# A change to a kernel

A Trainium2 kernel in raw Bass. Each change is traced through the code before it is run; then its result is given, and at the end why.

## The inputs

From the reference program:

~~~python
D_MODEL = 1024
BATCH = 1
SEQ = 512
DEPTH = 2
N_MIXERS = 2
N_A_LAYERS = (DEPTH + N_MIXERS - 1) // N_MIXERS
N_B_LAYERS = DEPTH // N_MIXERS
D_FF = 4 * D_MODEL
RMS_EPS = 1e-6
ROPE_THETA = 10000.0
N_MOD = 6
D_RNN = 1280
LRU_BLOCKS = 5
LRU_BLOCK = D_RNN // LRU_BLOCKS
CONV_WIDTH = 4
LRU_C = 8.0
N_HEADS = 16
HEAD_DIM = D_MODEL // N_HEADS
KV_DIM = HEAD_DIM
IDX_HEADS = 8
IDX_DIM = 64
TOPK_MAX = 256
Q_BLOCK = 128
B_WIDTHS = (N_HEADS * HEAD_DIM, KV_DIM, KV_DIM, IDX_HEADS * IDX_DIM, IDX_DIM, IDX_HEADS)
B_IN = sum(B_WIDTHS)
B_SPLITS = tuple(int(v) for v in np.cumsum(B_WIDTHS)[:-1])
GRID_W = 64
CTX_LEN = 256
NORM_EPS = 1e-6
GDN_HEADS = 8
GDN_DK = 64
GDN_DV = 64
GDN_CONV = 5
GDN_CHUNK = 64
GDN_QK_W = GDN_HEADS * GDN_DK
GDN_V_W = GDN_HEADS * GDN_DV
MLA_HEADS = 8
MLA_NOPE = 64
MLA_ROPE = 32
MLA_V = 64
MLA_Q_LORA = 256
MLA_KV_LORA = 128
NA_HEADS = 8
NA_DIM = 64
NA_WIN_H = 8
NA_WIN_W = 16
NA_W = NA_HEADS * NA_DIM
GQA_HEADS = 8
GQA_KV_HEADS = 2
def setup_inputs(seed=0):
    out = dict(first_inputs(seed))
    for name, value in second_inputs(seed + 1).items():
        if name != "x":
            out[name + "_2"] = value
    return out
def setup_inputs(seed=0):
    import zlib
    import numpy as np
    out = dict(_drawn_inputs(seed))
    spreads = {}
    factors = {'norm_mix_g': 3.137,
     'norm_ffn_g': 3.414,
     'a_conv_b': 3.861,
     'a_gate_r_b': 8.0,
     'a_gate_i_b': 8.0,
     'b_q_norm_g': 8.0,
     'b_k_norm_g': 8.0,
     'b_mod_2': 6.067,
     'g_pre_mix_2': 5.113,
     'g_post_mix_2': 7.026,
     'g_pre_ffn_2': 4.87,
     'g_post_ffn_2': 21.812,
     'gdn_a_log_2': 3.469,
     'gdn_out_norm_2': 8.0,
     'mla_q_norm_2': 8.0,
     'mla_w_q_up_2': 3.057,
     'mla_kv_norm_2': 8.0,
     'na_rpb_2': 64.0,
     'gqa_q_norm_2': 21.572,
     'gqa_k_norm_2': 8.0}
    for name, (base, spread) in spreads.items():
        noise = np.random.default_rng([zlib.crc32(name.encode()), seed]).standard_normal(out[name].shape)
        drawn = base * np.exp(spread * noise) if base else spread * noise
        out[name] = jnp.asarray(drawn.astype(out[name].dtype))
    for name, factor in factors.items():
        out[name] = (out[name] * factor).astype(out[name].dtype)
    return out
~~~

## The kernel

This version passes the check below. Parts that the changes do not touch are left out, as marked.

~~~python
from contextlib import ExitStack
import numpy as np
import concourse.bass as bass
from concourse import mybir
F32 = mybir.dt.float32
F32R = mybir.dt.float32r
ALU = mybir.AluOpType
ACT = mybir.ActivationFunctionType
AXX = mybir.AxisListType.X
S, C, ST = 512, 256, 768
NEG = -1.0e30
GONE = -3.0e38
# ... lines 13 to 152 left out
    def now(self):
        return self.sem, self.n
# ... lines 155 to 160 left out
    def at(self, *event):
        for s in self.all:
            if event in s.when:
                return s.sem, s.when[event]
        assert Stage.counting, (self.name, event)
        return self.pe.sem, 0
# ... lines 167 to 172 left out
    def wait_ge(self, sem, value):
        if value > self.had.get(id(sem), 0):
            self.e.wait_ge(sem, value)
            self.had[id(sem)] = value
# ... lines 177 to 201 left out
def par(y):
    return slice(64 * y, 64 * y + 64)
# ... lines 204 to 242 left out
class Weights:
# ... lines 244 to 253 left out
    def tile(self, name, k, m, n=1):
        i = self.where[name, k, m]
        p, j = divmod(i, PANEL)
# ... lines 257 to 262 left out
class Modulation:
    count = 0
    def __init__(self, st, jobs, alloc_tiles, d_ada, sems, early=()):
        self.st, self.jobs, self.d_ada, self.sems, self.early = st, jobs, d_ada, sems, early
        self.slots = alloc_tiles(2, 2048)
        self.products = alloc_tiles(1, 1024)[0] if any(len(j[1]) > 1 for j in jobs) else None
# ... lines 269 to 284 left out
    def dve(self, v, at, D):
# ... lines 286 to 289 left out
        j, half = divmod(t, 2)
# ... lines 291 to 293 left out
        for c in range(2):
            x = 2 * half + c
            w = self.slot(t)[:, c * 1024:(c + 1) * 1024]
            for i, (cond, ready) in enumerate(conds):
                v.wait_ge(*ready())
                out, made = (w, []) if i == m - 1 else (self.products, [("products", 2 * t + c)])
                if made and ("products", 2 * t + c - 1) in D.when:
                    v.wait_ge(*self.st.at("products", 2 * t + c - 1))
# ... lines 302 to 306 left out
def program(nc, d_w, d_ada, d_const, d_rope, d_par, d_cond, d_rpb, d_x, d_ctx, d_out):
    with ExitStack() as es:
        with nc.sbuf_tensor("SB", [128, SBW], F32) as SB:
# ... lines 310 to 314 left out
        def alloc(n):
            a = SB[:, pos[0]:pos[0] + n]
            pos[0] += n
            assert pos[0] <= SBW, pos[0]
            return a
        def tiles(n, w):
            a = alloc(n * w)
            return [a[:, i * w:(i + 1) * w] for i in range(n)]
        cst, parm = alloc(NCONST), alloc(NPARAM)
# ... lines 324 to 334 left out
        RX = alloc(ST)
        MOD1 = alloc(96)
        MOD2 = alloc(192)
        SMALL = alloc(380)
# ... lines 339 to 358 left out
        def pairs(n, w):
            width = 3072 if w == ST else 4096
            out = []
            for _ in range(n):
# ... lines 363 to 367 left out
                alloc(2 * w)
# ... lines 369 to 376 left out
        def rounded_tiles(name, n, w, at=None):
            if at is None:
                at = pos[0]
                alloc(n * w)
# ... lines 381 to 386 left out
        def stage(name, at=arena0):
# ... lines 388 to 391 left out
        def after(e, st):
            i = stages.index(st)
# ... lines 394 to 407 left out
        def modulation(st, jobs, early=()):
# ... lines 409 to 426 left out
        def linear(e, st, g0, ring, name, mts, nkt, xs, chunks, ready, m=128, each=None, free=0):
            g = g0
            for i, mt in enumerate(mts):
                if each:
                    each(i)
                for k in range(nkt):
                    t, landed = W.tile(name, k, mt)
                    e.wait_ge(*landed)
                    for c, (lo, n) in enumerate(chunks):
                        if k == 0 and g + c - len(ring) >= free:
# ... lines 437 to 448 left out
        class Halves:
# ... lines 450 to 455 left out
            def group(self, j):
                i = self.first + j * GROUP
                p, o = divmod(i, PANEL)
# ... lines 459 to 471 left out
            def take(self, name, k, m, n=1):
                i = self.of[name, k, m]
                j, x = divmod(i, GROUP)
# ... lines 475 to 478 left out
        class HalvesInPlace(Halves):
            def group(self, j):
                i = self.first + j * GROUP
                p, o = divmod(i, PANEL)
# ... lines 483 to 520 left out
        def linear3(e, st, g0, ring, sp, name, mts, ks, xs, chunks, ready, each=None, free=0):
            g = g0
            for i, mt in enumerate(mts):
                if each:
                    each(i)
                for x, k in enumerate(ks):
# ... lines 527 to 530 left out
                    for c, (lo, n) in enumerate(chunks):
                        if x == 0 and g + c - len(ring) >= free:
# ... lines 533 to 548 left out
        def opening3(e, st, ring, sp, tiles_, nk, xs, chunks, ready, ks=range(16)):
# ... lines 550 to 607 left out
        def rglru(mod):
# ... lines 609 to 618 left out
            silu = alloc(1024)
# ... lines 620 to 827 left out
        def awake(e, count, at):
            for _ in range(count):
                e.mm(at, ident, ident)
        def square_sums_pe(e, P, st, acc, last):
# ... lines 832 to 835 left out
            awake(e, 18, banks[0][:, 0:128])
        def add_square(v, D, st, acc, t, mt, lo=0, n=S):
# ... lines 838 to 862 left out
        def ffn1(i, mod):
# ... lines 864 to 868 left out
            R, acc = tiles(2, S), alloc(ST)
# ... lines 870 to 916 left out
            def act(e):
# ... lines 918 to 930 left out
                for q in quarters:
                    for mt in range(8):
# ... lines 933 to 938 left out
                        elif i == 1:
# ... lines 940 to 1005 left out
        class QueryParts:
            def __init__(self, st, n, nqb, queries, slots, ready):
                self.st, self.n, self.nqb, self.queries, self.slots, self.ready = st, n, nqb, queries, slots, ready
            def act(self, e, A, h):
                if h < self.n:
                    y = par(h % 2)
# ... lines 1012 to 1016 left out
            def dve(self, v, D, h):
                if h < self.n:
                    y, other = par(h % 2), par(1 - h % 2)
# ... lines 1020 to 1026 left out
        class Attention:
# ... lines 1028 to 1055 left out
            def pe(self, e, hook=None):
                st, P = self.st, self.st.pe
                u = self.u0
                for i, s, _, t, pair, _ in self.steps():
                    if hook:
                        u = hook(i, u)
                    if s is not None:
# ... lines 1063 to 1065 left out
                        if s >= ns:
                            e.wait_ge(*st.at("score_read", s - ns))
# ... lines 1068 to 1085 left out
                    if pair is not None:
# ... lines 1087 to 1093 left out
                        for j in range(nt):
                            for hh in range(2):
                                e.mm(self.obanks[k % len(self.obanks)][par(hh), at:at + 128], self.V(2 * p + hh, b, j),
                                     self.PT[(2 * pair + hh) % 3][:, col(j)], j == 0, j == nt - 1).then_inc(*P.up(("value", pair)))
            def act(self, e, hook=None):
                st, A = self.st, self.st.act
                u = self.u0
                for i, s, _, t, _, done in self.steps():
# ... lines 1102 to 1121 left out
                    if s is not None:
# ... lines 1123 to 1130 left out
                        if n is None:
                            e.act(pb[:, 0:nk], ps[:, 0:nk], ACT.Exp, bias=mx, accum_out=s1).then_inc(*A.up(("exp", s), ("score_read", s)))
                        else:
                            e.act(pb[:, 0:nk], pb[:, 0:nk], ACT.Exp, bias=mx, accum_out=s1).then_inc(*A.up(("exp", s)))
            def dve(self, v, hook=None):
                st, D = self.st, self.st.dve
                u = self.u0
                for i, s, x, t, _, done in self.steps():
# ... lines 1139 to 1142 left out
                    if s is not None:
# ... lines 1144 to 1155 left out
                        else:
# ... lines 1157 to 1165 left out
                            v.ttr(pb[:, 0:n], ps[:, 0:n], mask, 1.0, first, ALU.add, ALU.max, mx).then_inc(
                                *D.up(("score_read", s)))
# ... lines 1168 to 1189 left out
        class HeadNorm:
            def __init__(self, st, chunks, hbanks, count, gain, xs, SQ, RST):
                self.st, self.chunks, self.hbanks, self.count, self.gain, self.xs = st, chunks, hbanks, count, gain, xs
                self.SQ, self.RST = SQ, RST
                self.uses = [(i, c) for i in range(len(xs)) for c in range(len(chunks(i)))]
            def bank(self, i, c):
                u = self.uses.index((i, c))
                before = self.uses[u - len(self.hbanks)] if u >= len(self.hbanks) else None
                return self.hbanks[u % len(self.hbanks)], before
# ... lines 1199 to 1270 left out
        def squares_act(e, A, st, mt, x, acc, SQ, lo=0, n=S):
# ... lines 1272 to 1274 left out
        def dsa(mod):
# ... lines 1276 to 1278 left out
            QT, QI, KK = tiles(8, S), tiles(4, S), alloc(S)
# ... lines 1280 to 1283 left out
            MK = [alloc(128 * (b + 1)) for b in range(4)]
            pos[0] = sc0 = -(-pos[0] // 64) * 64
            SC = [alloc(128 * (b + 1)) for b in range(4)]
            QP += [[t] for t in rounded_tiles("dsa_queries_later", 2, S, sc0)]
            m8 = alloc(8)
            HQ, HR, RT = tiles(3, S), tiles(2, S), tiles(2, S)
            scratch = pos[0]
            LT, KIZ, KI = tiles(3, S), tiles(2, S), alloc(S)
# ... lines 1292 to 1319 left out
            def scores_pe(e, b):
                nk = 128 * (b + 1)
                e.wait_ge(*st.at("index_key", 1))
                for h in range(8):
# ... lines 1324 to 1327 left out
                    e.mm(banks[4 + u % 2][:, 0:nk], QI[h // 2][:, col(b)], KIZ[h % 2][:, 0:nk]).then_inc(
                        *P.up(("index", u)))
            def pe(e):
# ... lines 1331 to 1361 left out
                def last_queries(i, u):
# ... lines 1363 to 1368 left out
                    elif i == 4:
# ... lines 1370 to 1372 left out
                linear3(e, st, 18, ring, hv, "b_out", range(8), range(8), H, LAT, lambda k, lo: [st.at("attended", k)], free=18)
                square_sums_pe(e, P, st, acc, SQ[1])
            def act(e):
# ... lines 1376 to 1391 left out
                for s in range(9):
# ... lines 1393 to 1399 left out
                    if s < 3:
                        nk = 128 * (s + 2)
                        for h in range(8):
                            u = 8 * s + h
                            e.wait_ge(*st.at("index", u))
# ... lines 1405 to 1488 left out
            def pool(e):
# ... lines 1490 to 1498 left out
                for y in range(2):
                    e.wait_ge(*st.at("turned", 0))
                    e.wait_ge(*G.now())
                    e.cp(KIZ[y][par(y), :], KI[par(y), :]).then_inc(*G.up(("index_key", y)))
# ... lines 1503 to 1557 left out
        class Post:
# ... lines 1559 to 1564 left out
            def pe(self, e, P):
# ... lines 1566 to 1572 left out
                if self.more:
                    awake(e, 14, banks[6][:, 256:384])
# ... lines 1575 to 1579 left out
                    awake(e, 14, banks[0][:, 0:128])
# ... lines 1581 to 1614 left out
        def even(m):
# ... lines 1616 to 1622 left out
            AB = alloc(6 * 32)
# ... lines 1624 to 1641 left out
            GG, z, z2, mx, spx, GL, ea = alloc(96), alloc(96), alloc(96), alloc(96), alloc(96), alloc(96), alloc(16)
# ... lines 1643 to 1657 left out
            def pe(e):
# ... lines 1659 to 1672 left out
                awake(e, 6, banks[6][:, 0:128])
# ... lines 1674 to 1678 left out
                awake(e, 9, banks[6][:, 0:128])
# ... lines 1680 to 1706 left out
            def act(e):
# ... lines 1708 to 1714 left out
                for mt in range(20):
# ... lines 1716 to 1737 left out
                    for c, (lo, n) in enumerate(BOTH):
# ... lines 1739 to 1743 left out
                        elif mt >= 12:
# ... lines 1745 to 1842 left out
        gdn_front = {}
        def mla(QKV, GT, MIXb, RAW, AB, mark, spill_landed):
# ... lines 1845 to 1850 left out
            T, rq, rk = tiles(3, S), alloc(ST), alloc(ST)
# ... lines 1852 to 1867 left out
            def sp(e):
# ... lines 1869 to 1874 left out
                gdn_front["sp"](e)
# ... lines 1876 to 1902 left out
                    for c, (lo, n) in enumerate(BOTH):
                        e.wait_ge(*st.at("transposed", u))
                        if h >= 4 and key == "q" and c == 0:
                            e.wait_ge(*st.at("score", 12 * (h // 2 - 1) - 1))
                        e.act(dst[0:rows, lo:lo + n], tb[u % 2][0:rows, 0:n], ACT.Copy).then_inc(*A.up(("tbank", u), (key, h, c)))
                        u += 1
                return u + 1
            def project_dve(v, h, u):
                v.wait_ge(*st.at("q_turn", h))
                if h >= 2:
                    v.wait_ge(*st.at("q_turned", h - 2))
                v.tt(RT[h % 2][64:96, :], tb[(u + 4) % 2][64:96, 0:S], K["sinM"][64:96, :], ALU.mult).then_inc(
                    *D.up(("tbank", u + 4), ("q_sin", h)))
                return u + 5
            def project_pool(e, h):
                q = QK[h // 2 % 2][h % 2][0][64:96, 0:S]
                e.wait_ge(*st.at("q_turn", h))
                e.tt(q, q, K["cosM"][64:96, :], ALU.mult).then_inc(*G.up())
# ... lines 1921 to 1931 stand in the diff
                e.wait_ge(spill_landed, 16)
                for c, (lo, n) in enumerate(BOTH):
                    for j in range(2):
                        e.wait_ge(*st.at("sq", c, j))
                        e.mm(banks[2 * c][:, 0:n], ones, T[j][:, 0:n], j == 0, j == 1).then_inc(*P.up(("q_sum", c)))
                    e.wait_ge(*st.at("sq", c, 2))
                    e.mm(banks[2 * c + 1][:, 0:n], ones, T[2][:, 0:n]).then_inc(*P.up(("kv_sum", c)))
                e.mm(banks[7][0:96, :], K["rot32"][0:96, 0:96], KPE[0:96, 0:S]).then_inc(*P.up(("k_turn",)))
                t, landed = W.tile("kvv", 0, 0, 4)
                awake(e, 14, banks[6][:, 0:128])
                e.wait_ge(*landed)
                for b in range(6):
                    e.wait_ge(*st.at("kv_normed", 0 if b < 4 else 1))
                    if b < 4:
                        e.wait_ge(*st.at("rms", (b + 0) // 2, b % 2))
                    e.mm(banks[b], KVD[:, col(b)], t).then_inc(*P.up(("v_sum", b), *(W.done("kvv", 0, 0, 4) if b == 5 else [])))
                for x in range(6):
                    e.wait_ge(*st.at("v", x))
# ... lines 1950 to 1954 left out
                att.pe(e, hooked(lambda h, x: project_pe(e, h, x), lambda i: gdn_front["pe"](e, i)))
            def act(e):
# ... lines 1957 to 1976 left out
                att.act(e, hooked(lambda h, x: project_act(e, h, x), lambda i: gdn_front["act"](e, i)))
            def dve(v):
# ... lines 1979 to 1995 left out
                att.dve(v, hooked(lambda h, x: project_dve(v, h, x), lambda i: gdn_front["dve"](v, i)))
            def pool(e):
                e.wait_ge(later_landed, 16)
                after(e, st)
                e.wait_ge(spill_landed, 16)
                k = KPE[64:96, 0:S]
                e.wait_ge(*st.at("k_turn"))
                e.tt(k, k, K["cosM"][64:96, :], ALU.mult).then_inc(*G.up())
                e.wait_ge(*G.now())
                e.wait_ge(*st.at("k_sin"))
                e.tt(k, k, RT[0][64:96, :], ALU.add).then_inc(*G.up())
                e.wait_ge(*G.now())
                for y in range(2):
                    for hh in range(2):
                        e.cp(QK[y][hh][1][64:96, :], KPE[64:96, :]).then_inc(*G.up(("k_pe", 2 * y + hh)))
                e.wait_ge(*G.now())
                for j in range(4):
                    x = QD[j % 2][:, 0:S] if j < 2 else QD[j % 2][:, S:ST]
                    e.wait_ge(*st.at("q_scaled", j))
                    e.ts(x, x, 96.0 ** -0.5, None, ALU.mult).then_inc(*G.up(("q_normed", j)))
                e.wait_ge(*G.now())
# ... lines 2017 to 2031 stand in the diff
            P, A, D, G = st.all
            QT, KT, VT_ = QKV[0:4], QKV[4:8], QKV[8:12]
            O = [Ob[:, b * 512:(b + 1) * 512] for b in range(6)]
            KB, KB1, DECAY = alloc(512), alloc(512), tiles(2, 1024)
            SS = tiles(2, 512)
            VB, KD, U, TQ = (tiles(2, 512) for _ in range(4))
            AT = tiles(2, 1024)
            Yd = tiles(2, 1024)
            Y = [Yd[d][:, y * 512:(y + 1) * 512] for d in range(2) for y in range(2)]
            BLK, INV = ([RX[par(d), i * 256:(i + 1) * 256] for d in range(2)] for i in range(2))
            OUTER = [RX[par(d), 512:576] for d in range(2)]
# ... lines 2043 to 2050 stand in the diff
            mt_of = lambda n: MTn[n % 3]
            dec = lambda n: DECAY[n % 3]
            kb = lambda n: (KB, KB1)[n % 2]
            mst = stages[stages.index(st) - 1]
            rms_at = alloc(48)
            assert pos[0] <= kept
            whole_m, whole_inverse, whole_turned = (nc.dram_tensor(x, [2, 8 * HEAD], F32, kind="Internal").ap()
                                                    for x in ("whole_m", "whole_inverse", "whole_turned"))
            decay_in, beta_in, m_out, blocks_in, inverse_out, inverse_in = (
                [sem(f"{x}{d}") for d in range(2)] for x in
                ("decay_in", "beta_in", "m_out", "blocks_in", "inverse_out", "inverse_in"))
# ... lines 2062 to 2075 stand in the diff
                if n == 11:
                    use("out", 5)
                use(n, "y", 0, 4), use(n, "y", 1, 4)
                if 1 <= n < 10:
                    use(n - 1, "s")
                use_front(n + 1, ("tok", 0), ("tok", 1))
                use(n, "d", 0, 4), use(n, "d", 1, 4)
                if 1 <= n < 10:
                    use(n - 1, "o")
                use(n, "y", 0, 5), use(n, "y", 1, 5)
                use(n, "t", 0, 4), use(n, "t", 1, 4)
                if n == 11:
                    use("out", 4)
                use_front(n + 1, ("kq", 0), ("kq", 1))
                use(n, "d", 0, 5), use(n, "d", 1, 5)
                if 1 <= n < 11:
                    use(n + 1, "vq", 0), use(n + 1, "vq", 1)
                use(n, "y", 0, 6), use(n, "y", 1, 6)
                use_front(n + 3, ("kk", 0), ("kk", 1))
# ... lines 2095 to 2108 left out
            order = {u: key for key, u in uses.items()}
            def bank(*key):
                return banks[uses[key] % 8]
            def free(e, *key):
                before = order.get(uses[key] - 8)
                if before:
                    e.wait_ge(*st.at("read", *before))
            def chunk(n):
                s, d = divmod(n, 2)
                c = tok[d][s]
                return d, c, col(c), c * 16 + d * 8
            def chunk_of(tile_, c):
                first = qkv0 + tile_ * ST
                return SB[:, first:first + 4 * ST].rearrange("p (x t) -> p x t", t=ST)[:, :, col(c)]
            def rows_of(whole, d, h0=0, heads=8):
                return bass.AP(whole.tensor, (8 * d + h0) * HEAD, [[128, 128], [HEAD, heads], [1, 128]])
            def blocks_of(whole, d):
                return bass.AP(whole.tensor, 8 * d * HEAD, [[HEAD // 8, 64], [128, 16], [1, 16]])
            def zeros_sp(e):
                for whole in (whole_inverse, whole_turned):
                    for d in range(2):
                        e.load(rows_of(whole, d), d_const[:, 0:128].unsqueeze(1).broadcast_to([128, 8, 128])).then_inc(zeros_out, 16)
            def front_sp(e):
                e.wait_ge(rows_out, 32)
                e.wait_ge(*mst.at("q_turn", 7))
                zeros_sp(e)
                e.wait_ge(*mst.at("panel", late - 1))
                gates_in(e, 0)
# ... lines 2137 to 2145 stand in the diff
                inverse_sp(e, 1)
                for n in range(10):
                    if n < 8:
                        gates_in(e, n + 4)
                    if n < 9:
                        blocks_sp(e, n + 3)
                    inverse_sp(e, n + 2)
                e.wait_ge(*st.at("md", 9, 1, 6))
                e.wait_ge(*st.at("at", 9, 1))
                panels(e, "e_out", 0, 0)
            def gates_in(e, n):
                d, c, cl, j0 = chunk(n)
                u = 2 * c + d
                if n >= 2:
                    e.wait_ge(*st.at("kk", n - 2, 1))
                if n >= 3:
                    e.wait_ge(*st.at("at", n - 3, 1))
                    e.wait_ge(*st.at("mt", n - 3, 1))
                e.load(dec(n), gate_rows[0, u].partition_broadcast(128)).then_inc(decay_in[d], 16)
                for y in range(2):
                    e.load(kb(n)[par(y), :], gate_rows[1, u, y * 512:(y + 1) * 512].partition_broadcast(64)).then_inc(beta_in[d], 16)
# ... lines 2167 to 2175 left out
            def inverse_sp(e, n):
                d = n % 2
                e.wait_ge(*st.at("inverse", n))
                e.wait_ge(zeros_out, 64)
                if n >= 2:
                    e.wait_ge(inverse_in[d], 32 * (n // 2))
                for whole, src in ((whole_inverse, INV), (whole_turned, INVT)):
                    e.load(blocks_of(whole, d), src[d].rearrange("p (r c) -> p r c", c=16)).then_inc(inverse_out[d], 16)
                e.wait_ge(inverse_out[d], 32 * (n // 2 + 1))
                if n >= 2:
                    e.wait_ge(*st.at("u_sum", n - 2))
                else:
                    e.wait_ge(*mst.at("score", 47))
                for dst, whole in ((DMd, whole_turned), (DTd, whole_inverse)):
                    e.load(g3(dst[d]), rows_of(whole, d)).then_inc(inverse_in[d], 16)
            def kk_pe(e, n):
                d, c, cl, j0 = chunk(n)
                for y in range(2):
                    free(e, n, "kk", y)
                e.wait_ge(*st.at("key_beta", n))
                for x in range(4):
# ... lines 2197 to 2206 stand in the diff
                    if n < 12:
                        kk_pe(e, n)
                def kq(n):
                    if n < 12:
                        d, c, cl, j0 = chunk(n)
                        for y in range(2):
                            free(e, n, "kq", y)
                        for x in range(4):
                            for y in range(2):
                                e.mm(bank(n, "kq", y)[:, col(x)], KT[x][par(y), cl], QT[x][par(y), cl]).then_inc(*P.up(("kq", n, y)))
                def tokens(n, i):
                    if n < 12:
                        d, c, cl, j0 = chunk(n)
                        free(e, n, "tok", i)
                        for f in range(4):
                            e.tr(bank(n, "tok", i)[:, col(f)], (KT, VT_)[i][f][:, cl], ident).then_inc(*P.up(("tok_T", n, i)))
                def past(n, i):
                    if 2 <= n < 12:
                        d, c, cl, j0 = chunk(n)
                        e.wait_ge(*st.at("state", n - 2))
                        free(e, n, "vq", i)
                        for x in range(4):
                            e.mm(bank(n, "vq", i)[:, col(x)], (KT, QT)[i][x][:, cl], SS[d][:, col(x)]).then_inc(*P.up(("vq", n, i)))
                def out(b):
                    free(e, "out", b)
                    e.wait_ge(*st.at("o_normed", b))
                    for f in range(4):
                        e.tr(bank("out", b)[:, col(f)], O[b][:, col(f)], ident).then_inc(*P.up(("o_T", b)))
                after(e, st)
                def out_of(n):
                    d = n % 2
                    free(e, n, "o")
                    e.wait_ge(*st.at("u", n))
                    e.wait_ge(*st.at("at", n, 0))
                    e.wait_ge(*st.at("at", n, 1))
                    for h in range(8):
                        e.mm(bank(n, "o")[:, col(h, 64)], AT[d][:, col(h)], U[d][:, col(h, 64)]).then_inc(*P.up(("o_sum", n)))
                def state(n):
                    d = n % 2
                    free(e, n, "s")
                    e.wait_ge(*st.at("u", n))
# ... lines 2248 to 2259 stand in the diff
                    if n == 11:
                        out(5)
                    e.wait_ge(inverse_in[d], 32 * (n // 2 + 1))
                    r, q = par(1 - d), par(d)
                    def busy(count, *key):
                        for _ in range(count):
                            e.mm(bank(*key)[:, 0:128], ident, ident)
                    def doubled(lv):
                        for y in range(2):
                            free(e, n, "y", y, lv)
                        busy(BUSY["y", lv](n), n, "y", 0, lv)
                        if lv > 4:
                            e.wait_ge(*st.at("d", n, 1, lv - 1))
                        for h in range(8):
                            for y in range(2):
                                e.mm(bank(n, "y", y, lv)[par(y), col(h, 64)], g3(mt_of(n))[par(y), h, par(y)], g3(DMd[d])[par(y), h, par(y)]).then_inc(
                                    *P.up(("md", n, y, lv)))
                    def corrected(lv):
                        for y in range(2):
                            free(e, n, "d", y, lv)
# ... lines 2280 to 2284 left out
                        for h in range(8):
                            for y in range(2):
                                e.mm(bank(n, "d", y, lv)[par(y), col(h, 64)], g3(DTd[d])[par(y), h, par(y)], g3(Yd[d])[par(y), h, par(y)]).then_inc(
                                    *P.up(("dy", n, y, lv)))
                    def turned(lv):
                        for y in range(2):
                            free(e, n, "t", y, lv)
# ... lines 2292 to 2308 left out
                    for y in range(2):
                        free(e, n, "y", y, 6)
# ... lines 2311 to 2315 left out
                    kk(n + 3)
                    turned(5)
                    for y in range(2):
                        free(e, n, "d", y, 6)
# ... lines 2320 to 2325 left out
                    free(e, n, "u")
# ... lines 2327 to 2330 left out
                    for h in range(8):
                        e.mm(bank(n, "u")[:, col(h, 64)], DT[g0 + h % 2][:, col(h // 2)], VB[d][:, col(h, 64)]).then_inc(*P.up(("u_sum", n)))
                    if n == 9:
                        state(n)
                    if n == 11:
                        out(2), out(1)
                    if n >= 9:
                        out_of(n)
                out(3)
                free(e, "end")
                awake(e, 12, bank("end")[:, 0:128])
                out(0)
                awake(e, 20, bank("end")[:, 0:128])
            def decay_act(e, n, y):
                d, c, cl, j0 = chunk(n)
                e.wait_ge(*st.at("decay_arg", n))
                for x in range(4):
                    j = j0 + 2 * x + y
# ... lines 2349 to 2356 stand in the diff
                        for y in range(2):
                            decay_act(e, n, y)
                def square(b):
                    for w in (st.at("o_added", complete[b]), st.at("at", 10, 1), st.at("mt", 11, 1)):
                        e.wait_ge(*w)
                    if b in (3, 0):
                        e.wait_ge(*st.at("o_square_sum", 5 if b else 4))
                    e.act(squares[b], O[b], ACT.Square).then_inc(*A.up(("o_square", b)))
                def inv_rms_of(b, rr):
                    e.wait_ge(*st.at("o_square_sum", b))
                    e.act(rr, rr, ACT.Ln, scale=1.0 / 64, bias=K["eps"]).then_inc(*A.up())
# ... lines 2368 to 2374 stand in the diff
                    r, q = par(1 - d), par(d)
                    for lv in (4, 5):
                        if lv == 5:
                            for y in range(2):
                                e.wait_ge(*st.at("md", n, y, 6))
                                e.act(g3(Y[g0 + y])[r, :, q], h3(bank(n, "y", y, 6)[r, 0:256]), ACT.Copy).then_inc(*A.up(("y", n, y, 6), ("read", n, "y", y, 6)))
                        for y in range(2):
                            e.wait_ge(*st.at("dt_T", n, y, lv))
                            e.act(DT[g0 + y], bank(n, "t", y, lv), ACT.Copy).then_inc(*A.up(("dt", n, y, lv), ("read", n, "t", y, lv)))
                        if lv == 4:
                            decay(n + 3)
                        if lv == 4 and n == 10:
                            square(5), square(4), square(2), square(1)
                        if lv == 5 and n == 11:
                            square(3)
                    e.wait_ge(*st.at("u_sum", n))
                    if n >= 2:
                        e.wait_ge(*st.at("o_sum", n - 2))
# ... lines 2393 to 2395 left out
                        inv_rms_of(4, rms[:, 0:32])
                    if n == 11:
                        inv_rms_of(3, rms[:, 32:40])
                square(0)
                inv_rms_of(0, rms[:, 40:48])
            def decay_arg_dve(v, n):
                d, c, cl, j0 = chunk(n)
                v.wait_ge(decay_in[d], 16 * (n // 2 + 1))
                v.tt(g3(dec(n)), g3(dec(n)), K[("negF", "negB")[d]].unsqueeze(1).broadcast_to([128, 8, 128]), ALU.add).then_inc(
                    *D.up(("decay_arg", n)))
                v.wait_ge(beta_in[d], 32 * (n // 2 + 1))
                v.tt(g3(kb(n)), g3(kb(n)), chunk_of(4, c), ALU.mult).then_inc(*D.up(("key_beta", n)))
            def products_dve(v, n, y):
                d = n % 2
                v.wait_ge(*st.at("kk", n, y))
                v.wait_ge(*st.at("decay", n, y))
                if n >= 3:
                    v.wait_ge(*st.at("md", n - 3, y, 6))
# ... lines 2414 to 2424 stand in the diff
                    if n < 12:
                        decay_arg_dve(v, n)
                def products(n, y):
                    if n < 12:
                        products_dve(v, n, y)
                def past(n):
                    if 2 <= n < 12:
                        d, c, cl, j0 = chunk(n)
                        v.wait_ge(*st.at("vq", n, 0))
                        v.wait_ge(*st.at("o_sum", n - 2))
                        v.tt(h3(U[d]), h3(bank(n, "vq", 0)), bc(BE[:, j0:j0 + 8], 64), ALU.mult).then_inc(*D.up(("past", n), ("read", n, "vq", 0)))
                def carried(n):
                    if 2 <= n < 12:
                        d, c, cl, j0 = chunk(n)
                        v.wait_ge(*st.at("vq", n, 1))
                        v.wait_ge(*st.at("o_added", n - 2))
                        v.tt(h3(TQ[d]), h3(bank(n, "vq", 1)), bc(EG[:, j0:j0 + 8], 64), ALU.mult).then_inc(
                            *D.up(("carried", n), ("read", n, "vq", 1)))
# ... lines 2443 to 2485 left out
                    d, c, cl, j0 = chunk(n)
                    if n >= 2:
                        v.wait_ge(*st.at("vq", n, 1))
                        v.tt(g3(SS[d]), g3(SS[d]), bc(GLP[:, j0 // 2:j0 // 2 + 4], 128), ALU.mult).then_inc(*D.up(("decayed", n)))
                def state(n):
                    d = n % 2
                    if n >= 2:
                        v.wait_ge(*st.at("decayed", n))
                    v.wait_ge(*st.at("s_sum", n))
                    for y in range(2):
                        t = g3(SS[d])[par(y), :, par(y)]
                        v.tt(t, t, h3(bank(n, "s")[par(y), 0:256]), ALU.add).then_inc(*D.up(("state", n), ("read", n, "s")))
                def out_of(n):
                    d = n % 2
                    v.wait_ge(*st.at("o_sum", n))
                    if n >= 2:
                        v.wait_ge(*st.at("carried", n))
# ... lines 2503 to 2512 stand in the diff
                    if 1 <= n < 10:
                        state_decay(n - 1)
                    decay_arg(n + 3)
                    if n == 11:
                        gated(5)
                    for lv in (4, 5):
                        for y in range(2):
                            v.wait_ge(*st.at("md", n, y, lv))
                            if n >= 2 or lv > 4:
                                v.wait_ge(*(st.at("dy", n, y, lv - 1) if lv > 4 else st.at("dy", n - 2, y, 6)))
                            v.tt(g3(Yd[d])[par(y), :, par(y)], h3(bank(n, "y", y, lv)[par(y), :]),
                                 K[("lvF", "lvB")[d]][par(y), lv * 128 + 64 * y:lv * 128 + 64 * y + 64].unsqueeze(1).broadcast_to([64, 8, 64]),
                                 ALU.mult).then_inc(*D.up(("y", n, y, lv), ("read", n, "y", y, lv)))
                        if lv == 4 and 1 <= n < 10:
                            state(n - 1)
                        if lv == 5 and 1 <= n < 10:
                            out_of(n - 1)
                        for y in range(2):
                            v.wait_ge(*st.at("dy", n, y, lv))
                            t = g3(DMd[d])[par(y), :, par(y)]
                            v.tt(t, t, h3(bank(n, "d", y, lv)[par(y), :]), ALU.subtract).then_inc(*D.up(("d", n, y, lv), ("read", n, "d", y, lv)))
# ... lines 2534 to 2539 left out
                    r, q = par(1 - d), par(d)
                    scores(n + 1, 0), scores(n + 1, 1)
                    past(n + 1), carried(n + 1)
                    products(n + 3, 0), products(n + 3, 1)
# ... lines 2544 to 2563 left out
            def inverse_pool(e, n):
                if n < 12:
                    d = n % 2
                    a3, x3 = (t.rearrange("p (r c) -> p r c", c=16) for t in (BLK[d], INV[d]))
                    if n >= 2:
                        e.wait_ge(inverse_out[d], 32 * (n // 2))
                    e.wait_ge(*G.now())
                    e.memset(INV[d], 0.0).then_inc(*G.up())
                    e.wait_ge(*G.now())
                    e.memset(INV[d][:, 0:256:17], 1.0).then_inc(*G.up())
                    e.wait_ge(blocks_in[d], 16 * (n // 2 + 1))
                    for k in range(15, 0, -1) if d == 0 else range(15):
                        r, c = (slice(0, k), slice(k, 16)) if d == 0 else (slice(k + 1, 16), slice(0, k + 1))
                        shape = [64, r.stop - r.start, c.stop - c.start]
                        t = OUTER[d][:, 0:shape[1] * shape[2]].rearrange("p (r c) -> p r c", c=shape[2])
                        e.wait_ge(*G.now())
                        e.tt(t, a3[:, r, k:k + 1].broadcast_to(shape), x3[:, k:k + 1, c].broadcast_to(shape), ALU.mult).then_inc(*G.up())
                        e.wait_ge(*G.now())
                        e.tt(x3[:, r, c], x3[:, r, c], t, ALU.subtract).then_inc(*G.up())
                    e.wait_ge(*G.now())
# ... lines 2584 to 2590 stand in the diff
                def inverse(n):
                    if n < 12:
                        inverse_pool(e, n)
                after(e, st)
                def added(n):
                    c = chunk(n)[1]
                    e.wait_ge(*st.at("o", n))
                    e.wait_ge(*st.at("o_zero", c))
                    if n:
                        e.wait_ge(*st.at("o_added", n - 1))
                    e.tt(O[c], O[c], TQ[n % 2], ALU.add).then_inc(*G.up(("o_added", n)))
                inverse(1)
                for b in range(6):
                    e.memset(O[b], 0.0).then_inc(*G.up(("o_zero", b)))
                for n in range(12):
                    d = n % 2
                    if 1 <= n < 10:
                        added(n - 1)
# ... lines 2609 to 2616 left out
        def even_out(m, QKV, MIXb, at, spill_landed):
# ... lines 2618 to 2623 left out
            acc, SQ = alloc(ST), tiles(2, S)
# ... lines 2625 to 2676 left out
        def ffn2(i, m, both):
# ... lines 2678 to 2686 left out
            acc, SQ = alloc(wdt), tiles(2, S)
# ... lines 2688 to 2793 left out
        def odd(m):
# ... lines 2795 to 2804 left out
            GKP, group_values = rounded_tiles("odd_keys", 4, ST), alloc(6 * 128)
# ... lines 2806 to 2897 left out
            def act(e):
# ... lines 2899 to 2903 left out
                for g, (mt, c, lo, n) in enumerate(groups):
# ... lines 2905 to 2911 left out
                    elif mt < 8:
                        for y in range(2):
                            e.act(NKP[2 * (mt - 4) + y][1][par(y), lo:lo + n], ps[par(y), :], ACT.Copy).then_inc(*A.up(("key_hi", g)))
# ... lines 2915 to 2938 left out
            def dve(v):
# ... lines 2940 to 2948 left out
                for g, (mt, c, lo, n) in enumerate(groups):
                    if 4 <= mt < 8:
                        ps = banks[ring[g % 6]][:, 0:n]
                        v.wait_ge(*st.at("key_hi", g))
                        for y in range(2):
                            f, r = NKP[2 * (mt - 4) + y]
                            v.tt(r[par(1 - y), lo:lo + n], ps[par(y), :], f[par(y), lo:lo + n], ALU.subtract).then_inc(
# ... lines 2956 to 2964 left out
            def pool(e):
# ... lines 2966 to 2973 left out
                for y in range(2):
                    rows = par(1 - y)
# ... lines 2976 to 2993 left out
        def odd_attention(OUT, QP, parts, NKP, NV, GKP, GV, mark):
# ... lines 2995 to 3022 left out
            def pe(e):
                after(e, st)
                def first_items(i, u):
                    if i in (2, 3):
                        awake(e, 18 if i == 2 else 4, att.tbanks[1][:, 0:128])
# ... lines 3028 to 3040 left out
            def pool(e):
                after(e, st)
                for y in range(2):
                    rows = par(1 - y)
# ... lines 3045 to 3062 left out
        def odd_out(m, OUT, Y, keys_at, bias_at):
# ... lines 3064 to 3067 left out
            acc, SQ = alloc(S), tiles(2, S)
# ... lines 3069 to 3134 left out
        for st in stages:
# ... lines 3136 to 3240 left out
~~~

## The check

Each version is built for the chip and then run in the instruction-level simulator with its race detector on. The run must end, and the outputs must be finite and agree with the reference within bounds. A version can fail by a data race, a semaphore race, a deadlock, NaN or inf, wrong values, a read of memory that it has not written, or a refusal by the build. The simulator fills memory that was never written with NaN and refuses most reads of bytes that still belong to an earlier tile.

## Change 1, to the kernel above

~~~diff
--- before.py
+++ after.py
@@ -1921,11 +1921,11 @@
                 e.wait_ge(*G.now())
                 e.wait_ge(*st.at("q_sin", h))
                 e.tt(q, q, RT[h % 2][64:96, :], ALU.add).then_inc(*G.up(("q_turned", h)))
+            project_at = {4: 2, 8: 3, 16: 4, 20: 5, 24: 6, 28: 7}
             def hooked(project, front):
                 def hook(i, u):
-                    p, r = divmod(i, 12)
                     front(i)
-                    return project(2 * (p + 1) + r // 4 - 1, u) if p < 3 and r in (4, 8) else u
+                    return project(project_at[i], u) if i in project_at else u
                 return hook
             def pe(e):
                 after(e, st)
@@ -2017,15 +2017,12 @@
                 for h in range(2):
                     project_pool(e, h)
                 def later_heads(i):
-                    p, r = divmod(i, 12)
-                    if p < 3 and r in (4, 8):
+                    if i in project_at:
                         e.wait_ge(*G.now())
-                        project_pool(e, 2 * (p + 1) + r // 4 - 1)
+                        project_pool(e, project_at[i])
                         e.wait_ge(*G.now())
                     gdn_front["pool"](e, i)
                 att.pool(e, later_heads)
-                e.wait_ge(*G.now())
-                gdn_front["pool"](e, 53)
             return sp, pe, act, dve, pool
         def gdn(QKV, qkv0, GT, Ob, at):
             st = stage("gdn", at)
@@ -2043,8 +2040,7 @@
             late = W.where["e_out", 0, 0] // PANEL
             spare = wslot[(late + 1) % NSLOT]
             MTn, DMd, DTd = ([XREG[:, i * 2048 + d * 1024:i * 2048 + (d + 1) * 1024] for d in range(2)] for i in range(3))
-            INVT = alloc(256)
-            INVT = [INVT[par(d), :] for d in range(2)]
+            INVT = [spare[par(d), 2048:2304] for d in range(2)]
             MTn = [spare[:, 0:1024]] + MTn
             DECAY = [spare[:, 1024:2048]] + DECAY
             DM, DT = ([a[d][:, y * 512:(y + 1) * 512] for d in range(2) for y in range(2)] for a in (DMd, DTd))
@@ -2062,14 +2058,13 @@
             zeros_out = sem("zeros_out")
             hg = small(1)
             tok = (4, 5, 0, 1, 2, 3), (5, 4, 3, 2, 1, 0)
-            uses = {(0, "kk", 0): 1, (0, "kk", 1): 3}
+            uses = {(0, "kk", 0): -7, (0, "kk", 1): -5, (1, "kk", 0): 1, (1, "kk", 1): 3}
             def use(*key):
                 uses[key] = len(uses) + 2
             def use_front(n, *keys):
                 if n < 12:
                     for key in keys:
                         use(n, *key)
-            use_front(1, ("kk", 0), ("kk", 1))
             use_front(0, ("kq", 0), ("kq", 1), ("tok", 0), ("tok", 1))
             use_front(2, ("kk", 0), ("kk", 1))
             for n in range(12):
@@ -2137,9 +2132,9 @@
                 gates_in(e, 1)
                 blocks_sp(e, 0)
                 gates_in(e, 2)
+                inverse_sp(e, 0)
                 blocks_sp(e, 1)
                 gates_in(e, 3)
-                inverse_sp(e, 0)
             def sp(e):
                 after(e, st)
                 blocks_sp(e, 2)
@@ -2197,10 +2192,13 @@
                     for y in range(2):
                         e.mm(bank(n, "kk", y)[:, col(x)], KT[x][par(y), cl], kb(n)[par(y), col(x)]).then_inc(*P.up(("kk", n, y)))
             def front_pe(e, i):
-                if i == 48:
+                if i in (33, 46):
+                    n = 0 if i == 33 else 1
                     for y in range(2):
-                        e.wait_ge(*mst.at("score_read", 42 + y))
-                    kk_pe(e, 0)
+                        e.wait_ge(*mst.at("score_read", (30, 42)[n] + y))
+                    kk_pe(e, n)
+                elif i in (36, 37):
+                    e.wait_ge(*st.at("mt", 0, i - 36))
             def pe(e):
                 e.wait_ge(later_landed, 16)
                 def kk(n):
@@ -2248,12 +2246,8 @@
                     e.wait_ge(*st.at("kd", n))
                     for h in range(8):
                         e.mm(bank(n, "s")[par(h % 2), col(h // 2, 64)], KD[d][:, col(h, 64)], U[d][:, col(h, 64)]).then_inc(*P.up(("s_sum", n)))
-                kk(1)
+                kk(2)
                 kq(0), tokens(0, 0), tokens(0, 1)
-                free(e, 0, "y", 0, 4)
-                awake(e, 18, bank(0, "y", 0, 4)[:, 0:128])
-                kk(2)
-                awake(e, 60, bank(0, "y", 0, 4)[:, 0:128])
                 for n in range(12):
                     d, c, cl, j0 = chunk(n)
                     g0 = 2 * d
@@ -2349,8 +2343,9 @@
                     t = dec(n)[:, col(4 * y + x)]
                     e.act(t, t, ACT.Exp, bias=NG[:, j:j + 1]).then_inc(*A.up(("decay", n, y)))
             def front_act(e, i):
-                if 43 <= i < 47:
-                    decay_act(e, (i - 43) // 2, (i - 43) % 2)
+                if i in (33, 34, 41, 42, 45, 46):
+                    n = {33: 0, 41: 1, 45: 2}
+                    decay_act(e, n[i - 1] if i - 1 in n else n[i], 1 if i - 1 in n else 0)
             def act(e):
                 def decay(n):
                     if n < 12:
@@ -2368,7 +2363,6 @@
                     e.wait_ge(*A.now())
                     e.act(rr, rr, ACT.Exp, scale=-0.5).then_inc(*A.up(("o_rms", b)))
                 after(e, st)
-                decay(2)
                 for n in range(12):
                     d, c, cl, j0 = chunk(n)
                     g0 = 2 * d
@@ -2414,11 +2408,11 @@
                 v.tt(mt_of(n)[:, y * 512:(y + 1) * 512], bank(n, "kk", y), dec(n)[:, y * 512:(y + 1) * 512], ALU.mult).then_inc(
                     *D.up(("mt", n, y), ("read", n, "kk", y)))
             def front_dve(v, i):
-                if i in (40, 42):
-                    decay_arg_dve(v, (i - 40) // 2)
-                elif i == 50:
-                    products_dve(v, 0, 0)
-                    products_dve(v, 0, 1)
+                if i in (32, 40, 44):
+                    decay_arg_dve(v, (32, 40, 44).index(i))
+                elif i in (35, 48):
+                    for y in range(2):
+                        products_dve(v, 0 if i == 35 else 1, y)
             def dve(v):
                 v.wait_ge(later_landed, 16)
                 def decay_arg(n):
@@ -2503,10 +2497,8 @@
                         v.tt(TQ[d], TQ[d], bank(n, "o"), ALU.add).then_inc(*D.up(("o", n), ("read", n, "o")))
                     else:
                         v.cp(TQ[d], bank(n, "o")).then_inc(*D.up(("o", n), ("read", n, "o")))
-                products(1, 0), products(1, 1)
+                products(2, 0), products(2, 1)
                 scores(0, 0), scores(0, 1), keys(0), values(0)
-                decay_arg(2)
-                products(2, 0), products(2, 1)
                 for n in range(12):
                     d, c, cl, j0 = chunk(n)
                     g0 = 2 * d
@@ -2584,7 +2576,8 @@
                     e.cp(INVT[d].rearrange("p (r c) -> p r c", c=16), INV[d].rearrange("p (r c) -> p c r", c=16)).then_inc(*G.up(("inverse", n)))
                     e.wait_ge(*G.now())
             def front_pool(e, i):
-                if i == 53:
+                if i == 36:
+                    e.wait_ge(*G.now())
                     inverse_pool(e, 0)
             gdn_front.update(sp=front_sp, pe=front_pe, act=front_act, dve=front_dve, pool=front_pool)
             def pool(e):
~~~

### Trace

1. The diff, in order.
- Projection schedule: heads 6 and 7 move from i=28, 32 to i=24, 28 on all engines (QK tiles, transpose banks `tb`, counter `u`).
- The pool's trailing `G.now()` wait and the call with 53 go.
- `INVT` moves from its own 256 columns to `spare[par(d), 2048:2304]`.
- `uses`: kk(0) gets -7 and -5, kk(1) gets 1 and 3.
- `front_sp`: `inverse_sp(e, 0)` goes before `blocks_sp(e, 1)` and `gates_in(e, 3)`.
- `front_pe`: kk(0) at 33, kk(1) at 46, `mt` waits at 36 and 37. The later PE opening loses kk(1) and the warm-up matmuls.
- `front_act`: decay 0, 1, 2 at 33/34, 41/42, 45/46; `decay(2)` leaves the gdn stage.
- `front_dve`: arguments at 32, 40, 44; products at 35 and 48.
- `front_pool`: inverse(0) at 36.

2. Projection. The old rule gave 4→2, 8→3, 16→4, 20→5, 28→6, 32→7, and the table changes only the last two. Head 6 uses `QK[6 // 2 % 2]` = QK[1], last read by heads 2 and 3 in scores 12 to 23. The Act copy waits `st.at("score", 12 * (h // 2 - 1) - 1)` = score 23, which PE issued at i=23, before the hook at 24. So there is neither an overwrite nor a cycle. DVE for head 7 waits `q_turned` 5, made by pool at i=20. All engines share one table, so `u` advances alike.

3. Bank numbers. -7 % 8 = 1 and -5 % 8 = 3, so kk(0) and kk(1) both use banks 1 and 3. After four entries `len(uses) + 2` gives 6 and 7 for kq(0), 8 and 9 for tok(0), 10 and 11 for kk(2), as in the old numbering (two entries plus `use_front(1, ...)` also made four). `free` for (1,"kk",0) looks up 1-8 = -7 and waits for read(0,kk,0). Use 3 finds -5. Uses 9 and 11 find 1 and 3, read by DVE at i=48. Use 10 finds nothing at 2, but kk(2) is issued after `after(e, st)`. This numbering holds.

4. Do banks 1 and 3 collide with attention scores? The bank table is left out. In the old code kk(0) at i=48 waited only `score_read` 42 and 43, although scores 44 to 47 existed. Banks 1 and 3 must then be the second halves of the wide scores (768 keys), unused by the last four of each twelve. With that pattern the last wide scores of the third pair are 30 and 31, and the next are 36 and 37. The new PE code waits 30 and 31 at i=33, writes kk(0), and at 36 and 37 waits `st.at("mt", 0, i - 36)`, whose increment also marks the bank read. The hook runs before the score of the same i. kk(1) at 46 waits 42 and 43, with no wide score after it. Engine overlap within a bank, the collision the Trainium skill's PSUM page warns of, is closed by these waits.

5. Could the new waits form a cycle? DVE 32 waits `decay_in[0]` 16 and `beta_in[0]` 32, from `gates_in(0)`. SP needs `q_turn` 7 first, now PE i=28, and `panel` late-1. Had head 7 stayed at i=32 this would be tight; it moved earlier. PE 33 needs key_beta(0) from DVE 32. Act 33/34 need DVE 32. DVE 35 needs PE 33 and Act 34. PE 36 needs DVE 35. SP `blocks_sp(0)` follows mt(0), and pool 36 follows `blocks_in[0]` 16. Every edge leads back to an earlier step.

6. Middle and last trips. DVE 40 needs `gates_in(1)`, which has no compute wait. DVE 44 needs `decay_in[0]` 32, from `gates_in(2)`, which waits kk(0,1) from PE 33 and sits before `inverse_sp(e, 0)` on SP. PE 46 needs key_beta(1) from DVE 40, and DVE 48 needs PE 46 and Act 42. `inverse_sp(0)` waits pool 36 and score 47; nothing needed by score 47 comes later on SP. `gates_in(3)` waits at(0,1) from the gdn stage, where `scores(0, ...)` waits on nothing behind it on SP. No circular wait appears.

7. Act indices. 33 gives n=0, y=0; 34 finds 33 and gives y=1; 41/42 give n=1; 45/46 give n=2. No missing key is evaluated. The loop's `decay(n + 3)` starts at 3, so each decay is made once. `decay_arg` also starts at 3 there, after the three front ones.

8. mt(1) now lands in `XREG[:, 0:1024]` at DVE 48, inside the attention stage. Does a score still read it? Eight QK tiles of 768 columns are 6144, the span the three XREG pairs cover, and `inverse_sp` guards its XREG writes with score 47. DVE has handled score 47 at i=47, so its i=48 write follows that read. The allocation line itself is left out.

9. `gates_in(2)` may now write dec(2) and KB about thirteen steps sooner. KB is guarded by kk(0,1). KB, KB1 and DECAY total 3072 columns, the size of T, rq and rk (1536+768+768); `gates_in(0)` and `gates_in(1)` already wrote the front of that region behind `q_turn` 7. The placement is not printed, but nothing shows a later reader.

10. INVT. Are its bytes still weights? Pool writes it after the `blocks_in[0]` wait, which descends from mt(0), the gate loads and the `panel` late-1 wait. Before reuse, `inverse_out[d]` 32*(n//2) is waited. At the end, `inverse_sp(11)` waits both its output DMAs before `panels(e, "e_out", 0, 0)` on the same queue. MTn[0] and DECAY[0] end at column 2048, so there is no overlap, provided the slot is at least 2304 wide; its width is left out. `rms_at` only shifts down by 256.

11. Pool. The lost `G.now()` was on the mla counter; the new one names gdn's, at value 0. inverse(0) touches RX and INVT, not the q rows that pool turns. BLK is loaded after mt(0), and within the inverse each dependent pair has a `G.now()` wait. The INV memset in RX at i=36 has no cross-engine wait. The old one at 53 had none printed either except pool's own history, so a reader of RX in steps 36 to 52 would be a race. No printed mla line names RX.

12. Removed PE work: the `awake` matmuls carry no increment, and their `free(e, 0, "y", 0, 4)` is repeated in `doubled`. kk(1) is replaced by the front call, products(1) by DVE 48, so each event still has one producer.

13. Weighing. No printed line gives a certain failure. The riskiest new access is kk(0) in banks 1 and 3 amid attention; the `score_read` 30/31 waits and the `mt` waits at 36/37 close it. Residual doubt lies in the slot width for INVT and hidden uses of RX. The forecast is that the version passes.

Verdict before the run: it passes the check (chance of passing: 77 in 100).

### Result

The version passed the check. It also gave the right result on a Trainium2 chip.

## Why change 1 passed

A near version failed with a data race:

~~~text
RaceCondition: Single-core race (core 0)
WRITE(SB) without proper synchronization with prior op WRITE(SB) which is Activation instruction #1066, but this WRITE is only synchronized with Activation instructions through #1042.
Prior Instruction I-2833 : ACT Activation wait:S[mla_pe]>=493 out=[dt.float32@SB_set+50880:[[53000, 128], [1, 512]]] in=[dt.float32@PSB_set+2048:[[4096, 128], [1, 512]], 0, 1, 0] func=ActivationFunctionType.Copy  update:S[mla_act]++1
Current Instruction I-28096 :  PL TensorCopy wait:S[gdn_pool]>=32 out=[dt.float32@SB_set+51200:[[53000, 64], [1, 256]]] in=[dt.float32@SB_set+19264:[[53000, 64], [1, 16], [16, 16]]]  update:S[gdn_pool]++1
~~~

From that version to this one:

~~~diff
--- before.py
+++ after.py
@@ -2041,6 +2041,5 @@
             spare = wslot[(late + 1) % NSLOT]
             MTn, DMd, DTd = ([XREG[:, i * 2048 + d * 1024:i * 2048 + (d + 1) * 1024] for d in range(2)] for i in range(3))
-            INVT = alloc(256)
-            INVT = [INVT[par(d), :] for d in range(2)]
+            INVT = [spare[par(d), 2048:2304] for d in range(2)]
             MTn = [spare[:, 0:1024]] + MTn
             DECAY = [spare[:, 1024:2048]] + DECAY
~~~

The weakest place is `INVT`, because `inverse(0)` now runs on Pool at `if i == 36:`, while attention is still going. The version keeps it in a weight slot: `INVT = [spare[par(d), 2048:2304] for d in range(2)]`. Columns 0 to 2047 of `spare` hold `MTn[0]` and `DECAY[0]`, so these are disjoint. Pool's copy follows its `blocks_in` wait, reached through `gates_in(e, 0)`, which SP issues after `e.wait_ge(*mst.at("panel", late - 1))`. `blocks_sp` itself is not printed.

The near version differs only in `INVT = alloc(256)`, inside the arena that the mla stage still uses. The message names the copy into `INVT[0]`: 64 partitions, elements 51200 to 51455, waiting `gdn_pool` >= 32. That is 2 memsets plus 15 × 2 steps of the first inverse. The earlier write is an Activation `Copy` of 512 elements from 50880, ending at 51391, so 192 columns overlap. Pool's waits cover Activation only through #1042, not #1066.

The rule, from the message, is that a write needs a wait chain covering the other engine's earlier write to those bytes. In the kernel before the change, the same allocation was likely safe because `inverse_pool(e, 0)` ran at 53, and its `blocks_in` wait likely followed `products_dve` at 50.

The trace in hindsight. Step 10 decided it for the new `INVT`: it traces the weight slot back to the `panel` wait and checks the columns against `MTn[0]` and `DECAY[0]`. It does not ask why the old allocation had to go, so the hazard of attention's live tiles is missed, and step 13 ranks the PSUM banks first. Step 9 is false in "about thirteen steps sooner": `kk(0)` moves from 48 to 33 and the products from 50 to 35, fifteen steps each. Steps 4, 5, 8, 9, 10 and 11 lean on left-out lines: the score banks, `blocks_sp`, the `XREG` and arena layout, the slot width, and users of `RX`. The pass settles for the simulator the doubts about slot width and `RX`; the chip run gave right values too.

To carry over. When work of a later stage is moved into a stage still running, check each buffer it writes against the tiles the running stage still writes at the same addresses, and find the wait that orders the two engines.
